# A change to a kernel

A Trainium2 kernel in raw Bass. Each change is traced through the code before it is run; then its result is given, and at the end why.

## The inputs

From the reference program:

~~~python
D_MODEL = 1024
BATCH = 1
SEQ = 256
DEPTH = 1
D_MIX = D_MODEL
RWKV_WIDTH = D_MIX // 2
RWKV_HEAD_DIM = 64
RWKV_HEADS = RWKV_WIDTH // RWKV_HEAD_DIM
DECAY_LORA = 64
ICLR_LORA = 64
GATE_LORA = 128
GLA_V_WIDTH = D_MIX - RWKV_WIDTH
GLA_HEADS = 4
GLA_DV = GLA_V_WIDTH // GLA_HEADS
GLA_DK = GLA_DV // 2
GLA_K_WIDTH = GLA_HEADS * GLA_DK
GLA_GATE_LORA = 16
GLA_TAU = 16.0
GLA_CHUNK = 16
N_GROUPS = 4
EXPERTS_PER_GROUP = 8
N_EXPERTS = N_GROUPS * EXPERTS_PER_GROUP
TOP_K = 2
D_EXPERT = 512
MOE_BLOCK = 128
RMS_EPS = 1e-6
RWKV_GN_EPS = 64e-5
RWKV_SPLITS = (RWKV_WIDTH, RWKV_WIDTH, RWKV_WIDTH, DECAY_LORA, DECAY_LORA, ICLR_LORA, ICLR_LORA, GATE_LORA)
GLA_SPLITS = (GLA_K_WIDTH, GLA_K_WIDTH, GLA_V_WIDTH, GLA_GATE_LORA, GLA_GATE_LORA, GLA_V_WIDTH)
RWKV_COLS = sum(RWKV_SPLITS)
D_IN_PROJ = RWKV_COLS + sum(GLA_SPLITS)
DEPTH_2 = 2
N_EVEN = (DEPTH_2 + 1) // 2
N_ODD = DEPTH_2 // 2
Q_BLOCK = 128
EPS = 1e-6
SB_HEADS = 8
SB_HEAD_DIM = 64
MLA_HEADS = 8
def setup_inputs(seed=0):
    out = dict(first_inputs(seed))
    for name, value in second_inputs(seed + 1).items():
        if name != "x":
            out[name + "_2"] = value
    return out
def setup_inputs(seed=0):
    import zlib
    import numpy as np
    out = dict(_drawn_inputs(seed))
    spreads = {}
    factors = {'rw_ln_b': 4.122,
     'moe_b_coarse': 3.5,
     'moe_b_fine': 3.016,
     'att_q_latent_norm_2': 5.425,
     'att_kv_latent_norm_2': 3.754,
     'att_q_norm_2': 3.385,
     'att_k_norm_2': 4.162,
     'ssm_norm_2': 42.958,
     'ssm_a_re_2': 200.0,
     'dffn_norm_2': 5.68,
     'moe_norm_2': 4.348,
     'ssm_a_im_2': 2.9,
     'ssm_log_dt_2': 2.913,
     'ssm_b_re_2': 2.863,
     'ssm_b_im_2': 3.255,
     'ssm_c_re_2': 2.995,
     'ssm_c_im_2': 2.827}
    for name, (base, spread) in spreads.items():
        noise = np.random.default_rng([zlib.crc32(name.encode()), seed]).standard_normal(out[name].shape)
        drawn = base * np.exp(spread * noise) if base else spread * noise
        out[name] = jnp.asarray(drawn.astype(out[name].dtype))
    for name, factor in factors.items():
        out[name] = (out[name] * factor).astype(out[name].dtype)
    return out
~~~

## The kernel

This version passes the check below. Parts that the changes do not touch are left out, as marked.

~~~python
from contextlib import ExitStack
import numpy as np
import concourse.bass as bass
from concourse import mybir
F32 = mybir.dt.float32
ALU = mybir.AluOpType
ACT = mybir.ActivationFunctionType
AXX = mybir.AxisListType.X
P = 128
T = 256
TT = T // P
D = 1024
KT = D // P
# ... lines 14 to 21 left out
EXPM = float(np.exp(np.float32(-0.5)))
# ... lines 23 to 33 left out
N_E1, F1 = 32, 512
N_E2, F2 = 8, 3584
FC = 512
NFC = F2 // FC
CAP = P
HALF = CAP // 2
QUART = CAP // 4
THIRDS = 3 * QUART
ROOM = (CAP, THIRDS, THIRDS) + (HALF,) * 5
# ... lines 43 to 97 left out
NCONST = _n
class Ring:
    def __init__(self, banks, filled, emptied, stages):
        self.banks, self.filled, self.emptied = banks, filled, emptied
        self.at, n = {}, 0
        for name, count in stages:
# ... lines 104 to 106 left out
    def bank(self, n):
        return self.banks[n % len(self.banks)]
    def claim(self, pe, n):
        if n >= len(self.banks):
            pe.wait_ge(self.emptied, n - len(self.banks) + 1)
        return self.bank(n)
    def take(self, eng, n):
        eng.wait_ge(self.filled, n + 1)
        return self.bank(n)
    def landed(self, eng, n):
        eng.wait_ge(self.emptied, n + 1)
class Own:
    def __init__(self, eng, sem):
        self.eng, self.sem, self.n = eng, sem, 0
# ... lines 121 to 127 left out
def block_kernel(nc, a, out):
    ctx = ExitStack()
    with ctx:
        def sb(name, shape, dt=F32, stack=None):
            return (stack or ctx).enter_context(nc.sbuf_tensor(name, shape, dt))
        def sem(name):
            return ctx.enter_context(nc.semaphore(name))
        par = sb("par", [P, NPAR])
        rows = sb("rows", [P, NROW])
        con = sb("con", [P, NCONST])
        x_sb = sb("x_sb", [P, TT, D])
        xn = sb("xn", [P, TT, D])
        hT = sb("hT", [P, KT, T])
        st = sb("st", [P, 96])
# ... lines 142 to 146 left out
        def row(name):
            o, n = ROW[name]
            return rows[:, o:o + n]
        def cst(name, i=0, n=None):
            o, m = C0[name]
            n = m if n is None else n
            return con[:, o + i * n:o + i * n + n]
        ident = cst("ident")
        psum = [ctx.enter_context(nc.psum_tensor(f"ps{i}", [P, 512], F32)) for i in range(8)]
# ... lines 156 to 187 left out
        S = sb("S", [P, NCH, 4, HD], stack=rw)
# ... lines 189 to 197 left out
        both = xn[:, 0, 0:2 * T].rearrange("p (a b) -> p a b", a=2)
# ... lines 199 to 207 left out
        X, XT, WM = [sca[:, i, :].rearrange("p (t h c) -> p t h c", t=TT, h=NH) for i in range(3)]
# ... lines 209 to 219 left out
        att = ExitStack()
        sqkT = sb("sqkT", [P, 8, T], stack=att)
        sV = sb("sV", [P, TT, W], stack=att)
        lat = sb("lat", [P, TT, 416], stack=att)
# ... lines 224 to 263 left out
        hact = sb("hact", [P, 2, 4, T], stack=ffn)
# ... lines 265 to 268 left out
        msk = sb("msk", [P, TT, N_E1], stack=ffn)
        rank = sb("rank", [P, TT, N_E1], stack=ffn)
        cnt = sb("cnt", [P, 3], stack=ffn)
# ... lines 272 to 274 left out
        xgT = sb("xgT", [P, 2, KT, CAP], stack=ffn)
# ... lines 276 to 278 left out
        yacc = sb("yacc", [CAP, D], stack=ffn)
        packed8 = ExitStack()
        xgh = sb("xgh", [P, 2, KT, HALF], stack=packed8)
# ... lines 282 to 287 left out
        cnt8 = sb("cnt8", [P, 4, N_E2], stack=packed8)
# ... lines 289 to 291 left out
        yq = sb("yq", [P, D], stack=ffn)
        selTq = sb("selTq", [P, T], stack=ffn)
        hTq = sb("hTq", [P, 4, QUART], stack=ffn)
        slot += [sb(f"slot{i}", [P, KT, FC], stack=ffn) for i in (6, 7)]
        hact_ = hact[:, :, :, :].rearrange("p a b c -> p (a b c)")
# ... lines 297 to 308 left out
        slot_in = [sem(f"slot_in{i}") for i in range(8)]
        v_filled, v_emptied = sem("v_filled"), sem("v_emptied")
        s_filled, s_emptied = sem("s_filled"), sem("s_emptied")
# ... lines 312 to 318 stand in the diff
        gl_ops = sem("gl_ops")
        gl_states = sem("gl_states")
        raw_clear = sem("raw_clear")
# ... lines 322 to 349 left out
        maxed = sem("maxed")
        p_exp = sem("p_exp")
        p_ready = sem("p_ready")
        logit_max = sem("logit_max")
        logit_exp = sem("logit_exp")
        silu_done = sem("silu_done")
        ranked = sem("ranked")
        lined_up = sem("lined_up")
        route_known = sem("route_known")
        gu_read = sem("gu_read")
        down_read = sem("down_read")
        gate_read = sem("gate_read")
        s5_arg = sem("s5_arg")
# ... lines 363 to 381 left out
        V = Ring(psum[0:4], v_filled, v_emptied, [
            ("ln1", 4), ("gl_z", 2)]
            + [(f"gl{d}_{n}", 2) for d in range(DIRS) for n in ("q", "h")] + [(f"gl{d}_{n}", 2) for n in ("own", "y") for d in range(DIRS)]
            + [("kk", 2)]
            + [(f"rw{d}_{n}", c) for d in range(DIRS) for n, c in (("l", 8), ("inv", len(inv_at)), ("g", 2), ("r", 2), ("o", 2), ("s", 2), ("y", 2))]
# ... lines 387 to 393 stand in the diff
            return V.at[name] + n if n < 3 else V.at[name + "b"]
        S_ = Ring(psum[4:8], s_filled, s_emptied, [
# ... lines 396 to 398 left out
            + [("lat", 2), ("sqk", 4), ("sv0", 1), ("headsT", 8), ("sv1", 1)]
            + [("pair", 4 * HP)]
            + [("ffn", 4 * NFC), ("glu", 4)])
        wout = Ring(psum[4:8], wout_filled, wout_emptied, [("out", 4)])
        sticks = Ring(psum[0:2], stick_filled, stick_emptied, [(f"{n}{p}", 2) for p in range(HP) for n in ("z", "sums")])
        latents = Ring(psum[2:4], latent_filled, latent_emptied, [(f"s{p}", 2) for p in range(HP)])
        bu = Ring(psum[0:4], bu_filled, bu_emptied, [(i, 2) for i in range(8)])
        rotated = Ring(psum[4:6], turned_filled, turned_emptied, [(i, 2) for i in range(8)])
        s5y = Ring(psum[6:8], s5y_filled, s5y_emptied, [(i, 1) for i in range(8)])
        class Experts:
            def __init__(self, name, count, nfc, used, last_s):
                self.name, self.count, self.nfc, self.used, self.last_s = name, count, nfc, used, last_s
# ... lines 411 to 421 left out
            def items(self, first, last):
                out = []
                for c in range(self.nfc):
                    out += [f"gate{c}"] + [f"hT{c}"] * (not (first and c == 0)) + [f"up{c}"]
# ... lines 426 to 464 left out
        moe1 = Experts("moe1", N_E1, 1, moe1_use, S_.at["rw1_h"] + 1)
        moe2 = Experts("moe2", N_E2, NFC, moe2_use, S_.at["glu"] + 3)
# ... lines 467 to 543 left out
        def either(eng, x, inline, dense, packed, gathered=None):
# ... lines 545 to 552 left out
            eng.wait_ge(route_known, 1 if x is moe1 else 2)
# ... lines 554 to 577 left out
        def _(sp):
            def load(name, src, ring=None, item=None):
                if isinstance(ring, Ring):
                    sp.wait_ge(ring.filled, item + 1)
                elif ring is not None:
                    sp.wait_ge(ring, item)
                i, n = loads[name]
                sp.dma_start(slot[i][:, 0:src.shape[1], 0:src.shape[2]], src).then_inc(slot_in[i], 16)
            sp.dma_start(x_sb[:], a["x"][0].rearrange("(t p) d -> p t d", p=P)).then_inc(x_in, 16)
            sp.dma_start(par[:], a["par"]).then_inc(first_in, 16)
            sp.dma_start(ident, a["con"][:, 0:P]).then_inc(first_in, 16)
# ... lines 589 to 592 left out
            sp.dma_start(con[:, P:NCONST], a["con"][:, P:NCONST]).then_inc(tables_in, 16)
# ... lines 594 to 608 left out
            def unit(parity, gate, up, down, vwait, swait):
                s = 3 * parity
                if vwait is not None:
# ... lines 612 to 614 left out
                if swait is not None:
# ... lines 616 to 667 left out
            for n, k in (("s1", 0), ("s2", 1)):
                i, _ = loads[n]
                sp.wait_ge(down_read, N_E1 + NFC - 1)
                sp.dma_start(flat_slot(i), a["ssm_w_glu_2"][k]).then_inc(slot_in[i], 16)
            g2_, u2_, d2_ = a["moe_w_gate_2"], a["moe_w_up_2"], a["moe_w_down_2"]
            sp.wait_ge(v_emptied, V.at["glub"] + 1)
# ... lines 674 to 679 left out
            for n in range(UNITS + 1):
                if n < UNITS:
# ... lines 682 to 685 left out
                    if n >= 2:
                        sp.wait_ge(gate_read, N_E1 + n - 1)
                    sp.dma_start(flat_slot(s), g2_[chunk(n), :, :].rearrange("o p n -> (o p) n")
                                 ).then_inc(slot_in[s], 16)
                    if n >= 2:
                        sp.wait_ge(gu_read, N_E1 + NFC + n - 1)
                    sp.dma_start(flat_slot(s + 1), u2_[chunk(n), :, :].rearrange("o p n -> (o p) n")
                                 ).then_inc(slot_in[s + 1], 16)
                if n:
                    s = 3 * ((n - 1) % 2) + 2
                    if n >= 3:
                        sp.wait_ge(down_read, N_E1 + NFC + n - 2)
# ... lines 698 to 700 left out
            for j in range(4):
                t, c = j // 2, j % 2
                sp.wait_ge(out_ready, j + 1)
                sp.dma_start(parts[:, t, c, :], x_sb[:, t, c * 512:c * 512 + 512]).then_inc(out_done, 16)
            sp.wait_ge(out_done, 64)
        @block.tensor
        def _(pe):
            def mm(o, l, r, start=True, stop=True):
                return nc.tensor.matmul(o, l, r, start=start, stop=stop)
            def turn(name, t):
                pe.wait_ge(normed, TT * NORMS.index(name) + t + 1)
                for j in range(2):
                    b = V.claim(pe, tile_item(name, t, j))
                    for q in range(4):
                        c = (4 * j + q) * P
                        last = nc.tensor.transpose(b[:, q * P:q * P + P], xn[:, t, c:c + P], ident)
                    last.then_inc(V.filled, 1)
            def turned(name, t=TT - 1):
                V.landed(pe, tile_item(name, t, 1))
            def route(name, norm, t, c, n):
                turned(norm, t)
                project(V.claim(pe, tile_item(name, t))[:, 0:n], wr, t, c, n).then_inc(V.filled, 1)
            def turn_both(name):
                for t in range(TT):
                    turn(name, t)
# ... lines 726 to 729 left out
            def project(o, w, t, c, n):
                for k in range(KT):
                    last = mm(o, hT[:, k, t * P:t * P + P], w[:, k, c:c + n], k == 0, k == KT - 1)
                return last
# ... lines 734 to 754 left out
            for t in range(TT):
                project(S_.claim(pe, S_.at["gl_v"] + t)[:, :], w, t, 0, 512).then_inc(S_.filled, 1)
# ... lines 757 to 786 left out
            for d in range(DIRS):
                project(S_.claim(pe, S_.at["gl_og"] + d)[:, :], w, d, 0, 512).then_inc(S_.filled, 1)
# ... lines 789 to 1195 left out
            def packed(x):
# ... lines 1197 to 1335 left out
            def quads(x):
# ... lines 1337 to 1340 left out
                def hidden(e):
# ... lines 1342 to 1346 left out
                    for q in range(KT // 2):
                        for i in range(4):
                            k = q + KT // 2 * (i // 2)
                            last = mm(o[QUART * i:QUART * i + QUART, :], xgT[:, g % 2, k, c], w[i % 2][:, k, :],
                                      q == 0, q == KT // 2 - 1)
                    last.then_inc(ring.filled, 1)
                def turn_hidden(e):
                    pe.wait_ge(m.hid_ready, e + 1)
                    o = ring.claim(pe, ring.at["hT", e])
                    for f in range(4):
                        last = nc.tensor.transpose(o[:, f * QUART:f * QUART + QUART], hq[:, f * P:f * P + P],
                                                   ident[0:QUART, 0:QUART])
                    last.then_inc(ring.filled, 1)
                def down_proj(e):
                    w = weights(e, 2)[:].rearrange("p a b -> p (a b)").rearrange("p (t n) -> p t n", t=4)
                    ring.landed(pe, ring.at["hT", e])
# ... lines 1363 to 1375 left out
                def turn_choice(g):
                    pe.wait_ge(m.sel_weighted, g + 1)
                    o = ring.claim(pe, ring.at["selT", g])
                    for t in range(TT):
                        last = nc.tensor.transpose(o[:, t * P:t * P + P], sel[:, g % 2, t, :], ident)
                    last.then_inc(ring.filled, 1)
                for e in range(N_E1):
# ... lines 1383 to 1387 left out
                        turn_choice(g)
                    if j == 2 and g + 1 < m.groups:
                        gather_quad(g + 1)
# ... lines 1391 to 1396 stand in the diff
                for j in range(2):
                    o = ring.claim(pe, ring.at["x", g] + j)
                    for q in range(4):
                        c = (4 * j + q) * P
                        for t in range(TT):
                            last = mm(o[:, q * P:q * P + P], xn[:, t, c:c + P], sel[:, g % 2, t, :], t == 0, t == 1)
                    last.then_inc(ring.filled, 1)
            def gather_mixed(k):
# ... lines 1405 to 1407 left out
                src, width = sel if m.wide(k) else selh, ROOM[k]
                per = KT // m.banks_of(k)
                for j in range(m.banks_of(k)):
                    o = ring.claim(pe, ring.at["x", k] + j)
                    for q in range(per):
                        c = (per * j + q) * P
                        for t in range(TT):
# ... lines 1415 to 1429 stand in the diff
                    gather_quad(0)
                else:
                    for k in mix2.gathers(-1):
                        gather_mixed(k)
                either(pe, x, True, dense, *sparse)
            pe.wait_ge(router_in, 32)
            route("route1", "ln2", 0, 0, 36)
# ... lines 1437 to 1447 stand in the diff
                for k in range(2):
                    last = project_T(b[:, k * T:k * T + T], w, (2 * j + k) * P)
# ... lines 1450 to 1452 left out
            for j in range(2):
                b = V.claim(pe, V.at["lat"] + j)
                for k in range(2 - j):
                    for t in range(TT):
                        c = (2 * j + k) * P
                        last = nc.tensor.transpose(b[:, k * T + t * P:k * T + t * P + P], lat[:, t, c:c + P], ident)
                last.then_inc(V.filled, 1)
            V.landed(pe, V.at["lat"] + 1)
# ... lines 1461 to 1474 left out
            def values(t):
                project(S_.claim(pe, S_.at[f"sv{t}"])[:, :], arrived(pe, "a2"), t, 0, 512).then_inc(S_.filled, 1)
# ... lines 1477 to 1509 left out
            for hp in range(HP):
# ... lines 1511 to 1517 left out
                mm(middle, cst("ones"), blocks(lf)[:, :, 2, :], False, True).then_inc(sticks.filled, 1)
# ... lines 1519 to 1575 left out
            def s5_turned(i):
                for m in range(2):
# ... lines 1578 to 1581 left out
                    mm(b[:, T:2 * T], ident, vst[:, 0, m, 1, :], True, False)
# ... lines 1583 to 1610 left out
            for t in range(TT):
                for c in range(2):
                    if (t, c) == (1, 1):
                        turn("moe", 0)
# ... lines 1615 to 1618 left out
                                      k == 0, k == 3)
                        last.then_inc(ring.filled, 1)
            pe.wait_ge(router_in, 32)
# ... lines 1622 to 1628 stand in the diff
            def f(o, i, func, bias=0.0, scale=1.0, **k):
                return nc.scalar.activation(o, i, func, bias=bias, scale=scale, **k)
            def root(name, o, i):
                act.wait_ge(meansq, ROOTS.index(name) + 1)
                f(o, i, ACT.Sqrt).then_inc(rooted, 1)
            def empty(n, *moves):
                b = S_.take(act, n)
                for o, pick, scale in moves:
                    last = f(o, pick(b), ACT.Copy, scale=scale)
# ... lines 1638 to 1649 left out
            own(f(ge[:, :, :], ge[:, :, :], ACT.Exp, scale=-1.0))
# ... lines 1651 to 1653 left out
            for d in range(DIRS):
# ... lines 1655 to 1658 left out
                f(gP[:, d, 0, :], along_d, ACT.Exp, scale=1 / 16)
                f(gP[:, d, 1, :], along_d, ACT.Exp, scale=-1 / 16)
                f(gP[:, d, 2, :], gce[:, d].rearrange("p a b -> p (a b)"), ACT.Exp, scale=1 / 16)
                f(gPc[:, d, :], cend, ACT.Exp, scale=1 / 16).then_inc(gl_val, 1)
# ... lines 1663 to 1689 left out
            def decays(d):
# ... lines 1691 to 1693 left out
                f(BKh[:, 0, :, :], BKh[:, 1, :, :], ACT.Exp, scale=-EXPM).then_inc(cum_exp, 1)
                f(BK[:, 0, :, :], c.rearrange("p (a b) -> p a b", a=4), ACT.Exp, scale=EXPM).then_inc(cum_exp, 1)
                f(AR[:, :, :, 0, :], BK[:, 1, :, :].rearrange("p k (t c) -> p k t c", t=TT), ACT.Exp,
                  scale=-EXPM).then_inc(cum_exp, 1)
                f(AR[:, :, :, 1, :], c.rearrange("p (k t c) -> p k t c", k=4, t=TT), ACT.Exp,
                  scale=-EXPM).then_inc(cum_exp, 1)
                f(Pc[:, d, :].rearrange("p (g k) -> p k g", k=4),
                  c.rearrange("p (k g s) -> p k g s", k=4, s=CH)[:, :, :, end], ACT.Exp,
                  scale=-EXPM).then_inc(cum_exp, 1)
# ... lines 1703 to 1751 left out
            def gates(phase, n, credit, filled, emptied, done):
                for h in range(4):
                    act.wait_ge(filled, n + h + 1)
                    act.wait_ge(emptied, n + h - 1 + credit)
                    b = V.bank(phase + h)
                    f(sg[:, h % 2, :], b[:, 0:T], ACT.Silu).then_inc(done, 1)
            def dense(x):
                with act.Fori(0, x.count * x.nfc) as i:
                    gates(0, 4 * i, 4, x.hid_filled, x.hid_emptied, x.dense_silu)
            def gathered(x):
                def one(i, k, base, first, last):
                    at = {n: j for j, n in enumerate(x.items(first, last))}
                    ph = x.phase(k, first)
                    for c in range(x.nfc):
# ... lines 1766 to 1769 left out
                        f(sgx[:, :], psum[(ph + at[f"gate{c}"]) % 4][:, :], ACT.Silu).then_inc(x.silu, 1)
# ... lines 1771 to 1773 left out
            for t in range(TT):
                act.wait_ge(logit_max, t + 1)
                f(lg[:, t, 0:4], lg[:, t, 0:4], ACT.Exp, bias=st[:, 10 + t:11 + t], accum_out=st[:, 12 + t:13 + t])
                f(wexp[:, t, :], lm[:, t, :], ACT.Exp, bias=st[:, 14 + t:15 + t])
                f(st[:, 18 + t:19 + t], top[:, t, 1:2], ACT.Exp, bias=st[:, 14 + t:15 + t]).then_inc(logit_exp, 1)
            def quads(x):
                m, ring = quads1, quads1.ring
                for e in range(N_E1):
# ... lines 1782 to 1789 left out
                    b = ring.take(act, ring.at["y", e])
                    act.sem_inc(down_read, 1)
                    if e:
# ... lines 1793 to 1803 stand in the diff
            root("lat", st[:, 20:24], st[:, 16:20])
            def stick_projected(j):
                empty(S_.at["sqk"] + j, (sqkT[:, 2 * j:2 * j + 2, :].rearrange("p a b -> p (a b)"), whole,
                                         0.125 if j < 2 else 1.0))
            def soft(hp):
# ... lines 1809 to 1812 left out
                own(f(sp_, sp_, ACT.Exp, scale=-1.0))
                own.settle()
                f(sp_, sp_, ACT.Ln, bias=1.0).then_inc(z_soft, 1)
            def probabilities(hp):
                act.wait_ge(maxed, hp + 1)
                for k in range(2):
                    for q, c in enumerate((slice(0, P), slice(P, 3 * P))):
                        i = 2 * q + k
                        last = f(mp[:, k, c], mz[:, k, c], ACT.Exp, bias=st[:, 36 + i:37 + i], scale=MQK ** -0.5,
                                 accum_out=st[:, 40 + i:41 + i])
# ... lines 1823 to 1836 left out
            for hp in range(HP):
# ... lines 1838 to 1841 left out
                for k in range(2):
                    empty(pair_item(f"turned{k}", hp), (pTt[:, k, :], lambda b: b[:, 0:3 * P], 1.0))
# ... lines 1844 to 1874 left out
            def packed(x):
# ... lines 1876 to 1892 left out
        def _(pool):
# ... lines 1894 to 1897 left out
            def do(ins):
                own(ins)
                own.settle()
# ... lines 1901 to 1961 left out
            mul(gain_, gate_, over_tiles(row("ln_w"))).then_inc(rw_folded, 1)
# ... lines 1963 to 1977 left out
        def _(dve):
            own = Own(dve, dve_own)
            vec = nc.vector
            def tt(o, x, y, op):
                return vec.tensor_tensor(o, x, y, op)
# ... lines 1983 to 1987 left out
            def do(ins):
                own(ins)
                own.settle()
# ... lines 1991 to 2003 left out
            def sum_squares(t, c):
                cols = slice(c * 512, c * 512 + 512)
                own.settle()
                own(vec.tensor_tensor_reduce(out=xn[:, t, cols], in0=x_sb[:, t, cols], in1=x_sb[:, t, cols], scale=1.0,
                                             scalar=0.0, op0=ALU.mult, op1=ALU.add,
                                             accum_out=st[:, 2 * t + c:2 * t + c + 1]))
# ... lines 2010 to 2016 left out
            def scale(name, t):
# ... lines 2018 to 2021 left out
            def turned(name, t, j):
                b = V.take(dve, tile_item(name, t, j))
                tt(hT[:, 4 * j:4 * j + 4, t * P:t * P + P], b[:, :].rearrange("p (k c) -> p k c", k=4),
                   spread(pcol(name, 4 * j, 4), P), ALU.mult).then_inc(V.emptied, 1)
# ... lines 2026 to 2207 left out
            for d in range(DIRS):
                order = list(range(NCH))[::1 - 2 * d]
                lev, levt = (("levb", "levf") if d else ("levf", "levb"))
                def masked(n, o):
                    b = V.take(dve, n)
                    tt(o.rearrange("p h a b -> p h (a b)"), b[:, :].rearrange("p (h c) -> p h c", h=4),
                       tiled(cst("maskc", d, P), 4), ALU.mult).then_inc(V.emptied, 1)
                for t in range(TT):
                    n = V.at[f"rw{d}_l"] + 4 * t
                    for e in range(2):
                        b = V.take(dve, n + e)
                        tt(X[:, t, e:NH:2, :], b[:, 0:256].rearrange("p (h c) -> p h c", h=4),
                           tiled(cst(lev, 0, CH), 4), ALU.mult).then_inc(V.emptied, 1)
# ... lines 2221 to 2324 left out
            def logits1(t):
                b = V.take(dve, tile_item("route1", t))
                tt(lg[:, t, :], b[:, 0:36], row("rb"), ALU.add).then_inc(V.emptied, 1)
# ... lines 2328 to 2346 left out
            dve.sem_inc(ranked, 1)
# ... lines 2348 to 2353 left out
            def unit_hidden(hid, n, silus, parity, blocks):
                vf, ve, vp, done = hid
                for f in blocks:
# ... lines 2357 to 2359 left out
                    tt(hact[:, parity, f, :], b[:, T:2 * T], sg[:, f % 2, :], ALU.mult).then_inc(ve, 1)
# ... lines 2361 to 2378 left out
            def dense(x):
# ... lines 2380 to 2393 left out
                dve.wait_ge(x.out_emptied, 4 + 4 * x.count * x.nfc)
            def gathered(x):
# ... lines 2396 to 2400 left out
                def take(n):
                    dve.wait_ge(x.x_filled, n + 1)
# ... lines 2403 to 2410 left out
                def outputs(e):
                    for h in range(2):
                        dve.wait_ge(x.y_filled, 2 * e + h + 1)
                        vec.tensor_copy(yacc[:, h * 512:h * 512 + 512], psum[4 + h][:, :]).then_inc(x.y_emptied, 1)
# ... lines 2415 to 2423 left out
                def one(i, k, base, first, last):
# ... lines 2425 to 2430 left out
                    for c in range(x.nfc):
# ... lines 2432 to 2434 left out
                        if f"hT{c}" in at:
                            take(base + at[f"hT{c}"])
                            vec.tensor_copy(hTs[:, :, :].rearrange("p a b -> p (a b)"),
                                            psum[(ph + at[f"hT{c}"]) % 4][:, :]).then_inc(x.x_emptied, 1)
                        take(base + at[f"up{c}"])
                        tt(hsb[:, :], psum[(ph + at[f"up{c}"]) % 4][:, :], sgx[:, :], ALU.mult).then_inc(x.x_emptied, 1)
# ... lines 2441 to 2445 left out
                        if c == min(1, x.nfc - 1):
# ... lines 2447 to 2449 left out
                            vec.tensor_copy(selT[:, :], psum[(ph + at["selT"]) % 4][:, 0:T]).then_inc(x.x_emptied, 1)
# ... lines 2451 to 2457 left out
                vec.tensor_copy(hTs[:, :, :].rearrange("p a b -> p (a b)"),
                                psum[(x.phase(1, False) + len(x.items(False, True))) % 4][:, :]).then_inc(x.x_emptied, 1)
                outputs(x.count - 1)
                add(x.count - 1)
                dve.wait_ge(x.z_emptied, 4 * x.count + 2)
            def packed(x):
                m, ring = mix2, mix2.ring
                def places(k):
                    dst, width = xgT if m.wide(k) else xgh, ROOM[k]
                    per = KT // m.banks_of(k)
                    for j in range(m.banks_of(k)):
                        b = ring.take(dve, ring.at["x", k] + j)
                        tt(dst[:, m.lane(k) % 2, per * j:per * j + per, 0:width],
                           b[:, 0:per * width].rearrange("p (q c) -> p q c", q=per),
                           spread(pcol("moe", per * j, per), width), ALU.mult).then_inc(ring.emptied, 1)
# ... lines 2473 to 2495 left out
                def outputs(n):
                    k, c = m.seq[n]
                    lane = m.lane(k)
                    if ROOM[k] == THIRDS:
                        dve.wait_ge(m.y_filled, 2 * lane + 1)
                        vec.tensor_copy(yacc[0:THIRDS, 0:512], psum[4][0:THIRDS, :])
                        vec.tensor_copy(yacc[HALF:THIRDS, 512:1024], psum[4][THIRDS:CAP, :]).then_inc(m.y_emptied, 1)
# ... lines 2503 to 2505 left out
                        tt(o, psum[5][HALF:CAP, :], o, ALU.add).then_inc(m.y_emptied, 1)
                    elif m.wide(k):
                        for h in range(2):
                            dve.wait_ge(m.y_filled, 2 * lane + h + 1)
                            vec.tensor_copy(yacc[:, h * 512:h * 512 + 512], psum[4 + h][:, :]).then_inc(m.y_emptied, 1)
                    else:
                        dve.wait_ge(m.yh_filled, m.lane(k) + 1)
                        vec.tensor_copy(yacch[:, :], psum[6][:, :]).then_inc(m.yh_emptied, 1)
# ... lines 2514 to 2546 left out
            def quads(x):
# ... lines 2548 to 2561 left out
                def add(g):
                    for j in range(4):
                        t, c = j // 2, j % 2
                        b = ring.take(dve, ring.at["z", g] + j)
                        o = x_sb[:, t, c * 512:c * 512 + 512]
                        tt(o, b[:, :], o, ALU.add).then_inc(ring.emptied, 1)
                places(0)
                for e in range(N_E1):
# ... lines 2570 to 2588 left out
                    b = ring.take(dve, ring.at["hT", e])
# ... lines 2590 to 2592 left out
                    rows_ = slice(QUART * j, QUART * j + QUART)
                    halves(yq[rows_, 0:512], b, 1, 0).then_inc(m.y_half, 1)
                    halves(yq[rows_, 512:1024], b, 1, 1).then_inc(ring.emptied, 1)
# ... lines 2596 to 2606 stand in the diff
                do(tt(hot[:, 0], tiled(pos, n), spread(iota, n), ALU.is_equal))
                own(tt(hot[:, 1], hot[:, 0], tiled(iota, n), ALU.mult))
                own(ts(spare, cnt8[:, 0, :], HALF + 0.5, ALU.is_ge))
                own(ts(pos, cnt8[:, 0, :], THIRDS + 0.5, ALU.is_ge))
                own.settle()
                own(vec.tensor_reduce(key, hot[:, 1], AXX, ALU.add))
                own(vec.tensor_reduce(cnt[:, 1:2], spare, AXX, ALU.add))
                own(vec.tensor_reduce(cnt[:, 2:3], pos, AXX, ALU.add))
                own.settle()
                vec.tensor_copy(lineup[:, :], key).then_inc(lined_up, 1)
                own(ts(cnt[:, 1:2], cnt[:, 1:2], WIDE + 0.5, ALU.is_ge))
                do(ts(cnt[:, 2:3], cnt[:, 2:3], sum(w == CAP for w in ROOM) + 0.5, ALU.is_ge))
                do(tt(cnt[:, 1:2], cnt[:, 1:2], cnt[:, 2:3], ALU.max))
                do(ts(cnt[:, 1:2], cnt[:, 1:2], 2.0, ALU.mult))
            def by_order():
                n = N_E2
                for src, dst in ((rank, rank_o), (wexp, wexp_o)):
                    for t in range(TT):
                        do(tt(hot[:, 1], hot[:, 0], tiled(src[:, t, 0:n], n), ALU.mult))
                        do(vec.tensor_reduce(dst[:, t, :], hot[:, 1], AXX, ALU.add))
                    if dst is rank_o:
# ... lines 2628 to 2631 left out
            def choose_quad(g):
                m = quads1
                for t in range(TT):
                    ins = tt(by_expert(sel[:, g % 2, t, :]), tiled(cst("iota")[:, 0:QUART], 4),
                             spread(rank[:, t, 4 * g:4 * g + 4], QUART), ALU.is_equal)
                ins.then_inc(m.sel_ready, 1)
            def choose_mixed(k):
                m = mix2
                dst, width, copies = (sel, ROOM[k], 1) if m.wide(k) else (selh, HALF, 2)
                for t in range(TT):
                    for i in range(copies):
                        ins = ts(dst[:, m.lane(k) % 2, t, i * width:i * width + width], cst("iota")[:, 0:width],
                                 rank_o[:, t, k:k + 1], ALU.is_equal)
# ... lines 2645 to 2654 stand in the diff
                own.settle()
                do(ts(rank[:, :, 0:n], rank[:, :, 0:n], -1.0, ALU.add))
                if x is moe2:
                    do(ts(cnt[:, 0:1], cnt[:, 0:1], CAP + 0.5, ALU.is_ge))
                    signal(stt_(over[:, :], cnt[:, 0:1], 2.0, cnt[:, 1:2], ALU.mult, ALU.max), route_known, k)
                    by_order()
                    return
                choose_quad(0)
                do(ts(cnt[:, 1:2], cnt[:, 0:1], QUART + 0.5, ALU.is_ge))
                signal(stt_(over[:, :], cnt[:, 0:1], CAP + 0.5, cnt[:, 1:2], ALU.is_ge, ALU.add), route_known, k)
            ranks(1, moe1, V.at["rank1"])
            either(dve, moe1, False, dense, quads, gathered)
# ... lines 2667 to 2680 stand in the diff
                signal(ts(b, st[:, 2 + t:3 + t], st[:, 4 + t:5 + t], ALU.mult, EPS, ALU.add), meansq,
                       ROOTS.index(f"halves{t}") + 1)
            def half_scale(t):
                r = slice(32 + 2 * t, 34 + 2 * t)
                rooted_(f"halves{t}")
                do(vec.reciprocal(st[:, r], st[:, r]))
# ... lines 2687 to 2700 stand in the diff
                own(ts(x_sb[:, t, :], scaled[:, t, :], st[:, 32 + 2 * t:33 + 2 * t], ALU.mult))
            own.settle()
            dve.sem_inc(mixed, 1)
            S_.landed(dve, S_.at["lat"] + 1)
            for t in range(TT):
                for i, (lo, n) in enumerate(((0, 256), (256, 128))):
                    own(vec.tensor_tensor_reduce(out=sqr[:, lo:lo + n], in0=lat[:, t, lo:lo + n],
                                                 in1=lat[:, t, lo:lo + n], scale=1.0 / n, scalar=0.0, op0=ALU.mult,
                                                 op1=ALU.add, accum_out=st[:, 8 + 2 * t + i:9 + 2 * t + i]))
                own.settle()
            mean_square("lat", st[:, 8:12], st[:, 16:20], 1, EPS)
            rooted_("lat")
            do(vec.reciprocal(st[:, 20:24], st[:, 20:24]))
            for t in range(TT):
                for i, (lo, n) in enumerate(((0, 256), (256, 128))):
                    x = lat[:, t, lo:lo + n]
# ... lines 2717 to 2719 left out
            for k in range(3):
                j = V.at["lat"] + k // 2
# ... lines 2722 to 2731 left out
            for t in range(TT):
                own(vec.tensor_copy(kh[:, t, :, MN:MQK], tiled(lat[:, t, 384:416], NH)))
# ... lines 2734 to 2769 left out
            def latent_max(hp):
                for k in range(2):
                    b = latents.take(dve, latents.at[f"s{hp}"] + k)
                    own(tt(mz[:, k, 0:P], b[:, 0:P], cst("causal")[:, P:2 * P], ALU.add))
                    tt(mz[:, k, P:3 * P], b[:, P:3 * P], cst("causal"), ALU.add).then_inc(latents.emptied, 1)
# ... lines 2775 to 2966 left out
            for t in range(TT):
                for c in range(2):
# ... lines 2969 to 2971 left out
                    o = x_sb[:, t, c * 512:c * 512 + 512]
# ... lines 2973 to 2976 left out
                    if n == 2:
                        turned_tile("moe", 0)
                if t == 0:
                    first_normed("moe")
            last_normed("moe")
            def logits2(t):
                b = V.take(dve, tile_item("route2", t))
                vec.tensor_copy(lm[:, t, 0:8], b[:, 0:8]).then_inc(V.emptied, 1)
                V.landed(dve, tile_item("route2", t))
            logits2(0)
            turned_tile("moe", 1)
# ... lines 2988 to 2991 left out
            dve.sem_inc(ranked, 1)
            dve.wait_ge(logit_exp, 4)
            do(ts(st[:, 18:20], st[:, 18:20], 1.0, ALU.add))
# ... lines 2995 to 3001 stand in the diff
    e, k, n = w.shape
    t = w.reshape(e, k // P, P, n // width, width).transpose(0, 3, 2, 1, 4)
    return t.reshape(e * (n // width), P, k // P, width)
# ... lines 3005 to 3009 left out
def layout(x):
# ... lines 3011 to 3029 left out
    w_in, att = x["w_in"], x["att_w_in_2"]
    return {
# ... lines 3032 to 3035 left out
        "att_w_in_2": across(att[:, :, 0:1536]),
        "att_w_latent": across(att[:, :, 1536:], 416)[0],
        "att_w_out_2": across(x["att_w_out_2"]),
        "ssm_w_in_2": across(x["ssm_w_in_2"]),
        "ssm_w_glu_2": wide(across(x["ssm_w_glu_2"], D)),
# ... lines 3041 to 3073 left out
~~~

## The check

Each version is built for the chip and then run in the instruction-level simulator with its race detector on. The run must end, and the outputs must be finite and agree with the reference within bounds. A version can fail by a data race, a semaphore race, a deadlock, NaN or inf, wrong values, a read of memory that it has not written, or a refusal by the build. The simulator fills memory that was never written with NaN and refuses most reads of bytes that still belong to an earlier tile.

## Change 1, to the kernel above

~~~diff
--- before.py
+++ after.py
@@ -312,7 +312,7 @@
         dve_own, act_own = sem("dve_own"), sem("act_own")
         meansq = sem("meansq")
         rooted = sem("rooted")
-        half_done, half_squares = sem("half_done"), sem("half_squares")
+        half_done, half_squares, half_gained = sem("half_done"), sem("half_squares"), sem("half_gained")
         normed = sem("normed")
         gl_arg = sem("gl_arg")
         gl_val = sem("gl_val")
@@ -387,7 +387,7 @@
             + [("mixT", 2), ("ln2", 2), ("route1", 1), ("ln2b", 2), ("route1b", 1), ("rank1", 1),
                ("att", 4), ("lat", 2), ("q_up", 4), ("kv_up", 4), ("wout2", 3),
                ("dffn", 2), ("wout2b", 1), ("dffnb", 2), ("ffn", 4 * NFC), ("ssm", 4), ("u", 2), ("glu", 3),
-               ("moe", 2), ("glub", 1), ("route2", 1), ("moeb", 2), ("route2b", 1), ("rank2", 1)])
+               ("moe", 2), ("glub", 1), ("route2", 1), ("moeb", 2), ("route2b", 1), ("rank2", 2)])
         def tile_item(name, t, j=0):
             return V.at[name + "b"] + j if t and name + "b" in V.at else V.at[name] + 2 * t + j
         def out_item(name, n):
@@ -1391,6 +1391,9 @@
                     turn_hidden(e)
                     down_proj(e)
                 scatter(m.groups - 1)
+                idle = ring.bank(ring.at["hT", N_E1 - 1])
+                for _ in range(6):
+                    mm(idle[:, :], ident, con[:, P:P + 512])
             def gather_quad(g):
                 m, ring = quads1, quads1.ring
                 pe.wait_ge(m.sel_ready, g + 1)
@@ -1415,15 +1418,29 @@
                             last = mm(o[:, q * width:q * width + width], xn[:, t, c:c + P],
                                       src[:, b, t, 0:width], t == 0, t == 1)
                     last.then_inc(ring.filled, 1)
+            def keep_busy(count, width):
+                for _ in range(count):
+                    mm(psum[4][:, 0:width], ident, con[:, P:P + width])
             def experts(x, rank_item, *sparse):
+                keep_busy(1, 512)
                 pe.wait_ge(ranked, 1 if x is moe1 else 2)
+                n = x.count
+                if x is moe2:
+                    totals = V.claim(pe, rank_item - 1)[:, 0:n]
+                    mm(totals, cst("ones"), msk[:, 0, 0:n], True, False)
+                    mm(totals, cst("ones"), msk[:, 1, 0:n], False, True).then_inc(V.filled, 1)
                 b = V.claim(pe, rank_item)
-                n = x.count
                 mm(b[:, 0:n], cst("before"), msk[:, 0, 0:n])
                 mm(b[:, n:2 * n], cst("before"), msk[:, 1, 0:n], True, False)
-                mm(b[:, n:2 * n], cst("ones"), msk[:, 0, 0:n], False, True)
-                mm(b[:, 2 * n:3 * n], cst("ones"), msk[:, 0, 0:n], True, False)
-                mm(b[:, 2 * n:3 * n], cst("ones"), msk[:, 1, 0:n], False, True).then_inc(V.filled, 1)
+                last = mm(b[:, n:2 * n], cst("ones"), msk[:, 0, 0:n], False, True)
+                if x is moe1:
+                    mm(b[:, 2 * n:3 * n], cst("ones"), msk[:, 0, 0:n], True, False)
+                    last = mm(b[:, 2 * n:3 * n], cst("ones"), msk[:, 1, 0:n], False, True)
+                last.then_inc(V.filled, 1)
+                if x is moe1:
+                    keep_busy(1, 256)
+                else:
+                    keep_busy(3, 512)
                 V.landed(pe, rank_item)
                 S_.landed(pe, x.last_s)
                 if x is moe1:
@@ -1437,11 +1454,17 @@
             turn("ln2", 1)
             route("route1", "ln2", 1, 0, 36)
             experts(moe1, V.at["rank1"], quads, gathered)
-            turn_both("att")
+            turn("att", 0)
             w = arrived(pe, "a3")
-            for t in range(TT):
-                turned("att", t)
-                project(S_.claim(pe, S_.at["lat"] + t)[:, 0:416], w, t, 0, 416).then_inc(S_.filled, 1)
+            turned("att", 0)
+            b = S_.claim(pe, S_.at["lat"])
+            for k in range(KT):
+                if k == KT // 2:
+                    turn("att", 1)
+                last = mm(b[:, 0:416], hT[:, k, 0:P], w[:, k, 0:416], k == 0, k == KT - 1)
+            last.then_inc(S_.filled, 1)
+            turned("att", 1)
+            project(S_.claim(pe, S_.at["lat"] + 1)[:, 0:416], w, 1, 0, 416).then_inc(S_.filled, 1)
             def stick_project(n):
                 w, j = arrived(pe, f"a{n // 2}"), n % 2
                 b = S_.claim(pe, S_.at["sqk"] + n)
@@ -1622,7 +1645,7 @@
             route("route2", "moe", 0, 36, 8)
             turn("moe", 1)
             route("route2", "moe", 1, 36, 8)
-            experts(moe2, V.at["rank2"], packed)
+            experts(moe2, V.at["rank2"] + 1, packed)
         @block.scalar
         def _(act):
             own = Own(act, act_own)
@@ -1793,11 +1816,14 @@
                         ring.landed(act, ring.at["y", e - 1])
                     f(part[:, 1, :], b[2 * QUART:CAP, :], ACT.Copy).then_inc(m.y_copied, 1)
             either(act, moe1, False, dense, quads, gathered)
+            f(st[:, 94:95], ident[:, 0:1], ACT.Sqrt)
             act.wait_ge(half_done, 1)
             for t in range(TT):
                 f(xgT[:, t, :, :].rearrange("p a b -> p (a b)"), x_sb[:, t, :], ACT.Square,
                   accum_out=st[:, t:t + 1]).then_inc(half_squares, 1)
-            for t in range(TT):
+                act.wait_ge(half_gained, t + 1)
+                f(xn[:, t, :], hact[:, t, :, :].rearrange("p a b -> p (a b)"), ACT.Square, scale=D ** -0.5,
+                  accum_out=st[:, 2 + t:3 + t]).then_inc(half_squares, 1)
                 root(f"halves{t}", st[:, 32 + 2 * t:34 + 2 * t], st[:, 36 + 2 * t:38 + 2 * t])
             for t in range(TT):
                 empty(S_.at["lat"] + t, (lat[:, t, :], lambda b: b[:, 0:416], 1.0))
@@ -2596,11 +2622,10 @@
                 add(m.groups - 1)
                 dve.wait_ge(m.y_half, N_E1)
                 ring.landed(dve, ring.total - 1)
-            def in_order(b):
+            def in_order():
                 n = N_E2
                 iota = cst("iota")[:, 0:n]
                 key, pos, spare = cnt8[:, 1, :], cnt8[:, 2, :], cnt8[:, 3, :]
-                do(vec.tensor_copy(cnt8[:, 0, :], b[:, 2 * n:3 * n]))
                 do(stt_(key, cnt8[:, 0, :], float(n), iota, ALU.mult, ALU.subtract))
                 do(tt(hot[:, 0], tiled(key, n), spread(key, n), ALU.is_gt))
                 do(vec.tensor_reduce(pos, hot[:, 0], AXX, ALU.add))
@@ -2645,10 +2670,14 @@
                 ins.then_inc(m.sel_ready, 1)
             def ranks(k, x, item):
                 n = x.count
+                if x is moe2:
+                    vec.tensor_copy(cnt8[:, 0, :], V.take(dve, item - 1)[:, 0:n]).then_inc(V.emptied, 1)
+                    V.landed(dve, item - 1)
+                    in_order()
+                    own(vec.tensor_reduce(cnt[:, 0:1], cnt8[:, 0, :], AXX, ALU.max))
                 b = V.take(dve, item)
-                own(vec.tensor_reduce(cnt[:, 0:1], b[:, 2 * n:3 * n], AXX, ALU.max))
-                if x is moe2:
-                    in_order(b)
+                if x is moe1:
+                    own(vec.tensor_reduce(cnt[:, 0:1], b[:, 2 * n:3 * n], AXX, ALU.max))
                 stt_(rank[:, :, 0:n], b[:, 0:2 * n].rearrange("p (t e) -> p t e", t=TT), 1.0, msk[:, :, 0:n],
                      ALU.add, ALU.mult).then_inc(V.emptied, 1)
                 V.landed(dve, item)
@@ -2667,14 +2696,9 @@
             own.settle()
             dve.sem_inc(half_done, 1)
             scaled = hact[:, :, :, :].rearrange("p t a b -> p t (a b)")
-            def sum_half_squares(t):
-                do(tt(scaled[:, t, :], x_sb[:, t, :], row("lnf"), ALU.mult))
-                own(vec.tensor_tensor_reduce(out=xn[:, t, :], in0=scaled[:, t, :], in1=scaled[:, t, :],
-                                             scale=1.0 / D, scalar=0.0, op0=ALU.mult, op1=ALU.add,
-                                             accum_out=st[:, 2 + t:3 + t]))
             def half_means(t):
                 a, b = st[:, 36 + 2 * t:37 + 2 * t], st[:, 37 + 2 * t:38 + 2 * t]
-                dve.wait_ge(half_squares, t + 1)
+                dve.wait_ge(half_squares, 2 * t + 2)
                 own(ts(a, st[:, t:t + 1], 1.0 / D, ALU.mult, EPS, ALU.add))
                 own.settle()
                 do(vec.reciprocal(st[:, 4 + t:5 + t], a))
@@ -2687,14 +2711,15 @@
                 do(tt(st[:, r.start + 1:r.stop], st[:, r.start + 1:r.stop], st[:, r.start:r.start + 1], ALU.mult))
                 signal(ts(xn[:, t, :], scaled[:, t, :], st[:, r.start + 1:r.stop], ALU.mult), normed,
                        TT * NORMS.index("att") + t + 1)
-            sum_half_squares(0)
+            for t in range(TT):
+                tt(scaled[:, t, :], x_sb[:, t, :], row("lnf"), ALU.mult).then_inc(half_gained, 1)
+            dve.wait_ge(half_gained, TT)
             half_means(0)
-            sum_half_squares(1)
             half_scale(0)
+            turned("att", 0, 0)
             half_means(1)
-            turned("att", 0, 0)
+            turned("att", 0, 1)
             half_scale(1)
-            turned("att", 0, 1)
             turned("att", 1, 0)
             turned("att", 1, 1)
             for t in range(TT):
@@ -2995,7 +3020,7 @@
             do(vec.reciprocal(st[:, 20:22], st[:, 18:20]))
             for t in range(TT):
                 top_two(0, 8, t, True)
-            ranks(2, moe2, V.at["rank2"])
+            ranks(2, moe2, V.at["rank2"] + 1)
             either(dve, moe2, True, dense, packed)
 _RAW = ["x", "rw_g2", "att_w_q_up_2", "att_w_kv_up_2", "moe_router_2"]
 def across(w, width=FC):
~~~

### Trace

1. Hunks in order.
 - New semaphore `half_gained`.
 - V stage `rank2` grows from 1 item to 2.
 - PE `quads` gains six 512-column matmuls into `ring.bank(ring.at["hT", 31])`.
 - `keep_busy` writes `psum[4]`, called at both ends of the rank work in `experts`.
 - For moe2 the totals move to their own V item.
 - PE "att": tile 1's transposes go into the middle of the `lat` tile 0 accumulation.
 - PE and DVE pass `V.at["rank2"] + 1`.
 - ACT: a Sqrt into `st[:, 94:95]`, a second Square per tile, and `root` moved inside the loop.
 - DVE: `in_order()` reads `cnt8` directly, and `ranks` takes two items.
 - DVE: `sum_half_squares` is removed and the calls are reordered.

2. V numbering. With rank2 = n, the preceding items are route2 = n-4, moeb = n-3 and n-2, route2b = n-1. `V.claim(pe, n)` waits `v_emptied >= n-3`, so route2 is drained. `V.claim(pe, n+1)` waits n-2, so moeb's first item is drained. Banks n%4 and (n+1)%4 differ. PE increments `filled` once on the totals' second matmul and once on `last`. DVE increments `emptied` on the copy to `cnt8` and on the `stt_`. That is two and two, with waits of n+1 and n+2 on both sides. No printed V item follows rank2. Unseen lines could name `V.at["rank2"]`; the printed callers were both moved.

3. Accumulation groups. Totals: `ones`×msk0 with start, then `ones`×msk1 without, same columns 0:8. In b, columns 0:n get a start alone. Columns n:2n get a start, then the adding matmul directly after. No other start comes between the pair. moe1 keeps its third group, with `last` reassigned to its closing matmul. For moe2 the columns 2n:3n of b are unwritten; does anything read them? The reduce on them is now under `if x is moe1`, and `in_order` lost its `b`. Closed.

4. DVE `ranks` for moe2. `tensor_copy(cnt8[:, 0, :], ...)` increments `V.emptied`, and `V.landed(dve, item - 1)` waits for it before `in_order` reads. The removed `do(...)` had the same effect. `in_order` ends in `do`. The reduce to `cnt[:, 0:1]` is covered by the `own.settle()` that follows `V.landed(dve, item)`, before `CAP + 0.5` is compared. PE meanwhile reads `msk`, which `in_order` does not write.

5. `keep_busy(1, 512)` before the S_ wait. Could ACT or DVE still read `psum[4]`? For moe1 the last users are the `wout` items, bank 4 being item 0. Their result goes to `x_sb`, is normalised, and PE has passed `pe.wait_ge(normed, ...)` in `turn("ln2", 1)`. An S_ item in that bank must have been drained before wout reused it. For moe2, the S_ `glu` gates feed `x_sb` through DVE, and `turn("moe", 1)` has waited on the normalised second tile, which needs every glu item. Both readers are ordered through data. The mid waits of the chain are in omitted lines, but the version before the change passes with the race detector on, and the change does not touch this chain.

6. The second `keep_busy`. It writes the same bank behind the filled matmul. Later writers of bank 4 are PE as well. The Trainium skill's TensorE page says matmuls start and complete in program order, so a later producer's increment also covers these. Operands: `ident` [128,128] and `con[:, 128:640]`, fp32, 512 columns, one bank. `con` holds at least ident, ones, before, iota, causal (256), maskc (256), so 640 columns exist. Finite constants give no NaN under the identity; their values are not printed.

7. `idle` in quads. `down_proj(31)` has executed `ring.landed(pe, ring.at["hT", e])`, so DVE has finished with hT31. Do later items share its bank? After hT31 come y31 and z0..z3: distances 1 to 5. DVE may still read z0..z3 while these matmuls run. With a ring of six or more banks none of them is hT31's bank; with five, z3 would collide, and with four, z2 would. The ring's bank list is in omitted lines, so no fault follows. The next writers, `turn("att", 0)`, are PE.

8. DVE/ACT half sums, run by hand.
 - DVE: `half_done`=1; two `tt` raise `half_gained` to 1, 2; it waits 2. `half_means(0)` waits `half_squares >= 2`.
 - ACT: passes `half_done`; Square of x_sb tile 0 makes 1; `half_gained >= 1`; Square of hact tile 0 makes 2; `root("halves0")` waits `meansq`.
 - DVE signals `meansq`, and `half_scale(0)` waits for the root, then signals normed att 0.
 - ACT goes on: squares make 3, 4; `root("halves1")` waits.
 - DVE: `turned("att", 0, 0)` needs PE's first transposes, which need only normed att 0. `half_means(1)` waits 4, then `turned("att", 0, 1)`, then `half_scale(1)`.
 No cycle. Each semaphore has one incrementing engine with in-order updates, so each threshold has one meaning.

9. Values and overlaps. `scale=D ** -0.5` inside Square gives x²/1024, matching the old `1.0 / D`. Output `xn[:, t, :]` and input `hact[:, t]` are both 1024 wide. ACT's write of xn tile t precedes DVE's through `half_squares >= 2t+2`. Old PE readers of xn finished before `half_done`, since DVE has consumed the last z. The removed `do` on scaled: same-engine reads in `half_scale` are closed by `dve.wait_ge(half_gained, TT)`. The later overwrite of `x_sb` comes after 4, thus after ACT's reads.

10. `st[:, 94:95]`. `st` has 96 columns, so it is in bounds. `ident` was loaded long before, through PE work ACT has consumed. Whether another engine touches column 94 is not printed; the visible uses stay at 43 or below.

11. PE "att". `turned("att", 0)` waits for both tile 0 evacuations, which DVE reaches without tile 1's transposes. Four matmuls run on an S_ bank, then `turn("att", 1)` waits normed, which step 8 shows comes. Its transposes go to V banks 0..3, so the bits of the S_ bank (4..7) are untouched. k=4..7 then add with start False and stop at k=7. DVE writes `hT` columns P:2P while PE reads 0:P: disjoint. `turned("att", 1)` precedes tile 1's projection. The S_ claim comes earlier, yet after normed att 0, which follows the ring drain.

12. Weighing. No printed line gives a fault. The riskiest new accesses are the `idle` writes, whose clearance from z rests partly on an unseen bank count while `ring.landed(pe, ring.at["hT", e])` closes the old reader, and the early `psum[4]` write, closed by the `normed` wait in `turn`. The forecast is that the version passes.

Verdict before the run: it passes the check (chance of passing: 82 in 100).

### Result

The version passed the check.

## Why change 1 passed

A near version failed with a data race:

~~~text
PsumBankConflict: PSUM bank conflict (core 0): DVE READ(ps3) and the earlier PE WRITE(ps3) both use PSUM bank 3, partitions 0-31, and nothing orders them: the earlier instruction is PE instruction #4411 and engine DVE is only synchronized with PE instructions through #4408.
Prior Instruction I-7244 :  PE Matmult out=[dt.float32@ps3_set+8:[[512, 128], [1, 8]]] in=[dt.float32@msk_set:[[64, 128], [1, 8]], dt.float32@con_set+2432:[[2944, 128], [1, 128]]] start_tensor_calc=False stop_tensor_calc=True tile_size=(128, 128) tile_position=(0, 0)  update:S[v_filled]++1
[cut]
~~~

From that version to this one:

~~~diff
--- before.py
+++ after.py
@@ -354,5 +354,5 @@
         logit_exp = sem("logit_exp")
         silu_done = sem("silu_done")
-        ranked, counted = sem("ranked"), sem("counted")
+        ranked = sem("ranked")
         lined_up = sem("lined_up")
         route_known = sem("route_known")
@@ -388,5 +388,5 @@
                ("att", 4), ("lat", 2), ("q_up", 4), ("kv_up", 4), ("wout2", 3),
                ("dffn", 2), ("wout2b", 1), ("dffnb", 2), ("ffn", 4 * NFC), ("ssm", 4), ("u", 2), ("glu", 3),
-               ("moe", 2), ("glub", 1), ("route2", 1), ("moeb", 2), ("route2b", 1), ("rank2", 1)])
+               ("moe", 2), ("glub", 1), ("route2", 1), ("moeb", 2), ("route2b", 1), ("rank2", 2)])
         def tile_item(name, t, j=0):
             return V.at[name + "b"] + j if t and name + "b" in V.at else V.at[name] + 2 * t + j
@@ -1425,11 +1425,17 @@
                 keep_busy(1, 512)
                 pe.wait_ge(ranked, 1 if x is moe1 else 2)
+                n = x.count
+                if x is moe2:
+                    totals = V.claim(pe, rank_item - 1)[:, 0:n]
+                    mm(totals, cst("ones"), msk[:, 0, 0:n], True, False)
+                    mm(totals, cst("ones"), msk[:, 1, 0:n], False, True).then_inc(V.filled, 1)
                 b = V.claim(pe, rank_item)
-                n = x.count
-                mm(b[:, 2 * n:3 * n], cst("ones"), msk[:, 0, 0:n], True, False)
-                mm(b[:, 2 * n:3 * n], cst("ones"), msk[:, 1, 0:n], False, True).then_inc(counted, 1)
                 mm(b[:, 0:n], cst("before"), msk[:, 0, 0:n])
                 mm(b[:, n:2 * n], cst("before"), msk[:, 1, 0:n], True, False)
-                mm(b[:, n:2 * n], cst("ones"), msk[:, 0, 0:n], False, True).then_inc(V.filled, 1)
+                last = mm(b[:, n:2 * n], cst("ones"), msk[:, 0, 0:n], False, True)
+                if x is moe1:
+                    mm(b[:, 2 * n:3 * n], cst("ones"), msk[:, 0, 0:n], True, False)
+                    last = mm(b[:, 2 * n:3 * n], cst("ones"), msk[:, 1, 0:n], False, True)
+                last.then_inc(V.filled, 1)
                 if x is moe1:
                     keep_busy(1, 256)
@@ -1640,5 +1646,5 @@
             turn("moe", 1)
             route("route2", "moe", 1, 36, 8)
-            experts(moe2, V.at["rank2"], packed)
+            experts(moe2, V.at["rank2"] + 1, packed)
         @block.scalar
         def _(act):
@@ -2617,9 +2623,8 @@
                 dve.wait_ge(m.y_half, N_E1)
                 ring.landed(dve, ring.total - 1)
-            def in_order(b):
+            def in_order():
                 n = N_E2
                 iota = cst("iota")[:, 0:n]
                 key, pos, spare = cnt8[:, 1, :], cnt8[:, 2, :], cnt8[:, 3, :]
-                do(vec.tensor_copy(cnt8[:, 0, :], b[:, 2 * n:3 * n]))
                 do(stt_(key, cnt8[:, 0, :], float(n), iota, ALU.mult, ALU.subtract))
                 do(tt(hot[:, 0], tiled(key, n), spread(key, n), ALU.is_gt))
@@ -2667,8 +2672,11 @@
                 n = x.count
                 if x is moe2:
-                    dve.wait_ge(counted, k)
-                    in_order(V.bank(item))
+                    vec.tensor_copy(cnt8[:, 0, :], V.take(dve, item - 1)[:, 0:n]).then_inc(V.emptied, 1)
+                    V.landed(dve, item - 1)
+                    in_order()
+                    own(vec.tensor_reduce(cnt[:, 0:1], cnt8[:, 0, :], AXX, ALU.max))
                 b = V.take(dve, item)
-                own(vec.tensor_reduce(cnt[:, 0:1], b[:, 2 * n:3 * n], AXX, ALU.max))
+                if x is moe1:
+                    own(vec.tensor_reduce(cnt[:, 0:1], b[:, 2 * n:3 * n], AXX, ALU.max))
                 stt_(rank[:, :, 0:n], b[:, 0:2 * n].rearrange("p (t e) -> p t e", t=TT), 1.0, msk[:, :, 0:n],
                      ALU.add, ALU.mult).then_inc(V.emptied, 1)
@@ -3013,5 +3021,5 @@
             for t in range(TT):
                 top_two(0, 8, t, True)
-            ranks(2, moe2, V.at["rank2"])
+            ranks(2, moe2, V.at["rank2"] + 1)
             either(dve, moe2, True, dense, packed)
 _RAW = ["x", "rw_g2", "att_w_q_up_2", "att_w_kv_up_2", "moe_router_2"]
~~~

The delicate place is DVE's early read of the expert totals while PE is still computing the ranks. In the near version both used one bank. PE put the totals in `b[:, 2 * n:3 * n]` and signalled `counted`. It then wrote `b[:, 0:n]` and `b[:, n:2 * n]`, while DVE, past `dve.wait_ge(counted, k)`, read `V.bank(item)`.

The message fits. PE #4411 writes ps3 at column 8 and updates `v_filled`, so it is the last rank matmul. DVE is ordered only through #4408, three matmuls earlier, which is the one that carried `counted`. The DVE read is likely the `tensor_copy` of the totals, since the message names no DVE instruction.

The deciding rule stands in the message and in the Trainium skill's PSUM page: two engines on one bank and quadrant need ordering, even at disjoint columns.

Here `V.claim(pe, rank_item - 1)` gives the totals their own item. With `("rank2", 2)`, items n and n+1 fall in different banks of `psum[0:4]`. DVE copies the totals to `cnt8` from the first bank while PE writes the second. The rank bank is read only after `b = V.take(dve, item)`, which waits for `last.then_inc(V.filled, 1)`. For moe1 the totals stay in the shared bank, but `last` covers all its groups and DVE reads after that.

The trace in hindsight. The forecast was right. Step 2 decided it: "Banks n%4 and (n+1)%4 differ", with two `filled` and two `emptied` increments. Recounted, the claims wait for n-3 and n-2 and the takes for n+1 and n+2, as it says. Step 4 closed the read of `cnt8`. Step 12 ranked the `idle` and `psum[4]` writes as riskiest and passed over the overlap of early totals with later rank matmuls, which the near version broke. Step 7 rested on left-out lines for the ring's order and bank count, and step 5 partly on omitted waits. The pass shows that the simulator found no conflict at either place; it settles neither for a chip.

To carry over. When a consumer is released before the producer has finished a PSUM bank, check that every later write by the producer goes to another bank or quadrant, or is ordered after the read; disjoint columns of one bank and quadrant are not enough.
